# A change to a kernel

A Trainium2 kernel in Tile. Each change is traced through the code before it is run; then its result is given, and at the end why.

## The inputs

From the reference program:

~~~python
D_MODEL = 1024
BATCH = 1
SEQ = 256
DEPTH = 2
CHUNK = 64
N_A_LAYERS = max(1, DEPTH // 2)
N_B_LAYERS = DEPTH - N_A_LAYERS
GLA_HEADS = 4
GLA_DK = D_MODEL // 2 // GLA_HEADS
GLA_DV = D_MODEL // GLA_HEADS
GLA_GATE_RANK = 16
GLA_GATE_TAU = 16.0
GLA_HK = GLA_HEADS * GLA_DK
GLA_HV = GLA_HEADS * GLA_DV
GLA_IN = 2 * GLA_HK + 2 * GLA_HV + GLA_GATE_RANK
DIFF_HEADS = 8
DIFF_DH = D_MODEL // (2 * DIFF_HEADS)
DIFF_DV = 2 * DIFF_DH
DIFF_QK = DIFF_HEADS * DIFF_DH
Q_BLOCK = 128
REL_BUCKETS = 32
REL_MAX_DIST = 128
MOE_GROUPS = 4
MOE_EXPERTS_PER_GROUP = 4
MOE_EXPERTS = MOE_GROUPS * MOE_EXPERTS_PER_GROUP
MOE_TOPK = 2
MOE_FF = D_MODEL // 2
DEEPNORM_ALPHA = (2.0 * DEPTH) ** 0.25
DEEPNORM_BETA = (8.0 * DEPTH) ** -0.25
LN_EPS = 1e-5
NEG_INF = -1e30
D_CONV = 256
CONV_GROUPS = 4
CONV_WIDTH = 3
D_GMLP = 256
GMLP_HEADS = 4
GMLP_HEAD_DIM = D_GMLP // GMLP_HEADS
GMLP_CHUNK = 128
HEAD_DIM = 64
NSA_HEADS = 8
NSA_KV_HEADS = 2
NSA_GROUP = NSA_HEADS // NSA_KV_HEADS
def setup_inputs(seed=0):
    out = dict(first_inputs(seed))
    for name, value in second_inputs(seed + 1).items():
        if name != "x":
            out[name + "_2"] = value
    return out
def setup_inputs(seed=0):
    import zlib
    import numpy as np
    out = dict(_drawn_inputs(seed))
    spreads = {}
    factors = {'b_lam_k1': 8.0, 'b_lam_q2': 8.0, 'b_g_sub': 3.939, 'ck_b1_2': 2.935}
    for name, (base, spread) in spreads.items():
        noise = np.random.default_rng([zlib.crc32(name.encode()), seed]).standard_normal(out[name].shape)
        drawn = base * np.exp(spread * noise) if base else spread * noise
        out[name] = jnp.asarray(drawn.astype(out[name].dtype))
    for name, factor in factors.items():
        out[name] = (out[name] * factor).astype(out[name].dtype)
    return out
~~~

## The kernel

This version passes the check below. Parts that the changes do not touch are left out, as marked.

~~~python
import math
from contextlib import ExitStack
import concourse.bass as bass
import concourse.tile as tile
from concourse import mybir
from concourse.masks import make_identity
from concourse._compat import with_exitstack
F32 = mybir.dt.float32
F32R = mybir.dt.float32r
I32 = mybir.dt.int32
AF = mybir.ActivationFunctionType
ALU = mybir.AluOpType
AX = mybir.AxisListType.X
PSUM = bass.MemoryType.PSUM
DRAM = bass.MemoryType.DRAM
P = 128
T = 256
D = 1024
NK = D // P
# ... lines 20 to 23 left out
UNIT = 2048
# ... lines 25 to 36 left out
def block_kernel(ctx: ExitStack, tc: tile.TileContext, A: dict, out: bass.AP, stop=None, cap=CAP):
    nc = tc.nc
    V, S, G, PE = nc.vector, nc.scalar, nc.gpsimd, nc.tensor
    def pool(stack, **kw):
        return stack.enter_context(tc.tile_pool(**kw))
    def phase_pool(stack, name, bufs=1):
        return pool(stack, name=name, bufs=bufs, reuse_waits="tile")
    const = pool(ctx, name="const", bufs=1)
    stream = pool(ctx, name="stream", bufs=1)
    base = pool(ctx, name="base", bufs=1)
    tiny = pool(ctx, name="tiny", bufs=2)
    psum = pool(ctx, name="psum", bufs=2, space=PSUM)
    dram = pool(ctx, name="dram", bufs=1, space=DRAM)
    uid = [0]
    def nm(s):
        uid[0] += 1
        return f"{s}_{uid[0]}"
    def ps(tag):
        return psum.tile([P, 512], F32, tag=tag, name=nm(tag), bufs=4 if tag == "acc" else 2)
    next_unit = [0]
    behind = []
    def unit():
        u = next_unit[0]
        next_unit[0] += 1
        if u == 0:
            r = first
        else:
            r = stream.tile([P, UNIT], F32, tag="raw", name=f"raw{u}", bufs=RAW)
# ... lines 65 to 77 stand in the diff
        PE.matmul(o, ll, rh, start=False, stop=stop)
    def split(hi, lo, src):
        return [S.copy(hi, src), V.tensor_tensor(lo, src, hi, op=ALU.subtract)]
    def row_bcast(eng, dst, src, offset, n):
        eng.dma_start(dst, bass.AP(tensor=src.tensor, offset=src.offset + offset, ap=[[0, dst.shape[0]], [1, n]]))
    x32 = base.tile([P, NK, T], F32, tag="x32", name="x32_0")
    first = stream.tile([P, UNIT], F32, tag="raw", name="raw0", bufs=RAW)
    for q in range(2):
        nc.sync.dma_start(x32[:, q * 4:q * 4 + 4, :], A["xT"][:, q * 4:q * 4 + 4, :])
        nc.sync.dma_start(first[:, q * 1024:q * 1024 + 1024], A["wts"][0][:, q * 1024:q * 1024 + 1024])
    ident = const.tile([P, P], F32, name="ident")
    make_identity(nc, ident)
    io = const.tile([P, P], F32, name="io")
    G.iota(io, pattern=[[1, P]], base=1, channel_multiplier=0, allow_small_or_imprecise_dtypes=True)
    jp = const.tile([P, P], F32, name="jp")
    G.iota(jp, pattern=[[1, P]], base=0, channel_multiplier=-1, allow_small_or_imprecise_dtypes=True)
    mhalf = const.tile([P, 8], F32, name="mhalf")
    G.memset(mhalf, -0.5)
    rev = const.tile([P, 4], F32, name="rev")
    for i in range(4):
        G.memset(rev[:, i:i + 1], 4.0 - i)
    upper = const.tile([P, P], F32, name="upper")
    V.tensor_scalar(upper, jp, 0.0, None, op0=ALU.is_gt)
    ones = const.tile([P, P], F32, name="ones")
    G.memset(ones, 1.0)
    lower64 = const.tile([P, P], F32, name="lower64")
    V.tensor_scalar(lower64, jp, 0.0, None, op0=ALU.is_lt)
    V.memset(lower64[64:128, 0:64], 0.0)
# ... lines 106 to 110 left out
    V.tensor_scalar(mask_ge, jp, 0.0, None, op0=ALU.is_ge)
# ... lines 112 to 115 left out
    for qb in range(2):
        G.iota(cmp_end[:, qb], pattern=[[16, 15]], base=31 - qb * P, channel_multiplier=-1,
               allow_small_or_imprecise_dtypes=True)
    cmp_neg = const.tile([P, 2, 15], F32, name="cmp_neg")
    V.tensor_scalar(cmp_neg, cmp_end, 0.0, NEG, op0=ALU.is_gt, op1=ALU.mult)
    cmp_01 = const.tile([P, 2, 15], F32, name="cmp_01")
    V.tensor_scalar(cmp_01, cmp_end, 0.0, None, op0=ALU.is_le)
    base_e = const.tile([P, 4], F32, name="base_e")
    G.memset(base_e, math.e)
    def load_router(layer):
        rw = const.tile([P, NK, 20], F32, tag="route_w", name=nm("route_w"))
        rb = const.tile([P, 20], F32, tag="route_b", name=nm("route_b"))
        tc.keep_in_program_order(S.dma_start(rw, A["route_w"][layer]))
        row_bcast(S, rb, A["route_b"], layer * 20, 20)
        return rw, rb
    def rsqrt(dst, var, n):
        t = tiny.tile([P, 4], F32, tag="rs", name=nm("rs"), bufs=4)
        V.tensor_scalar(t[:, :n], var, EPS, None, op0=ALU.add)
        G.tensor_tensor(dst, t[:, :n], mhalf[:, :n], op=ALU.pow)
    ax = base.tile([P, 2, D], F32, name="ax")
    def new_pair():
        return (base.tile([P, NK, T], F32R, tag="xh", name=nm("xh")),
                base.tile([P, NK, T], F32R, tag="xl", name=nm("xl")))
    ln_idx = [0]
    def load_gb():
        i = ln_idx[0]
        ln_idx[0] += 1
        gb = base.tile([P, 2, D], F32, tag="gb", name=nm("gb"))
        row_bcast(S, gb.rearrange("p a b -> p (a b)"), A["lnp"], i * 2 * D, 2 * D)
        return gb
# ... lines 146 to 153 stand in the diff
            if self.accs is not None:
                for h in range(2):
                    sl = slice(h * 512, (h + 1) * 512)
                    V.scalar_tensor_tensor(r[:, sl], self.accs[tb][h], self.scale, r[:, sl],
                                           op0=ALU.mult, op1=ALU.add)
            st = tiny.tile([P, 2, 6], F32, tag="bst", name=nm("bst"))
            mv = tiny.tile([P, 2], F32, tag="mv", name=nm("mv"))
            rs = tiny.tile([P, 1], F32, tag="rstd", name=nm("rstd"))
            for h in range(2):
                V.bn_stats(st[:, h, :], r[:, h * 512:(h + 1) * 512])
            V.bn_aggr(mv, st.rearrange("p a b -> p (a b)"))
            rsqrt(rs, mv[:, 1:2], 1)
# ... lines 166 to 172 stand in the diff
                pt = ps("acc")
                for i in range(4):
                    k = q * 4 + i
                    PE.transpose(pt[:, i * P:(i + 1) * P], r[:, k * P:(k + 1) * P], ident)
                last = put((slice(None), slice(q * 4, q * 4 + 4), slice(tb * P, tb * P + P)),
                    pt.rearrange("p (a b) -> p a b", a=4))
            return last
    def ln_to_T(ln):
# ... lines 181 to 187 stand in the diff
    def check_stop(name):
        if stop == name:
            for tb in range(2):
                nc.sync.dma_start(out[0, tb * P:(tb + 1) * P, :], ax[:, tb, :])
            raise Stop()
    def mm_B(o, x, u, cb, tb=None):
        wh, wl = u
        ts_ = slice(0, T) if tb is None else slice(tb * P, tb * P + P)
        for k in range(NK):
            s = slice(k * 256 + cb * P, k * 256 + cb * P + P)
            mm3(o[:, ts_], wh[:, s], wl[:, s], x[0][:, k, ts_], x[1][:, k, ts_], k == 0, k == NK - 1)
    def mm_A(o, x, u, tb, half=None):
        wh, wl = u
        ts_ = slice(tb * P, tb * P + P)
        n = 256 if half is None else 512
        for kk in range(UNIT // n):
            k = kk + (4 * half if half else 0)
            s = slice(kk * n, kk * n + n)
            mm3(o[:, :n], x[0][:, k, ts_], x[1][:, k, ts_], wh[:, s], wl[:, s], k == 0, k == NK - 1)
    def out_proj(y, us, tb, accs):
        ts_ = slice(tb * P, tb * P + P)
        for n, (wh, wl) in enumerate(us):
            for kb in range(2):
                k = n * 2 + kb
                for h in range(2):
                    s = slice(kb * 1024 + h * 512, kb * 1024 + h * 512 + 512)
                    mm3(accs[h], y[0][:, k, ts_], y[1][:, k, ts_], wh[:, s], wl[:, s], k == 0, k == NK - 1)
    def rows_to_T(r, y, tb, k0, nk, tags):
        for q in range(0, nk, 4):
# ... lines 217 to 220 left out
            sl = (slice(None), slice(k0 + q, k0 + q + n), slice(tb * P, tb * P + P))
            split(y[0][sl], y[1][sl], pt[:, :n * P].rearrange("p (a b) -> p a b", a=n))
    def gla():
        with ExitStack() as st:
            c = phase_pool(st, "gla")
            w = phase_pool(st, "glaw", 2)
            x = new_pair()
            for q in range(4):
                sl = (slice(None), slice(q * 2, q * 2 + 2), slice(None))
                split(x[0][sl], x[1][sl], x32[sl])
# ... lines 231 to 239 left out
            pk = [ps("acc"), ps("acc")]
# ... lines 241 to 243 left out
            pl = ps("ma")
            for k in range(NK):
                PE.matmul(pl[:16, :T], wlr[:, k, :], x32[:, k, :], start=k == 0, stop=k == NK - 1)
            S.copy(lrT[0:16, :], pl[:16, :T])
            v = c.tile([P, 2, D], F32, name="v")
            def values(h):
                us = [unit(), unit()]
                po = [ps("ma"), ps("mb")]
# ... lines 252 to 258 left out
            y = c.tile([P, 2, D], F32, name="y")
            zs = y[:, 0, :].rearrange("p (a b) -> p a b", a=2)
            t = y[:, 1, :].rearrange("p (a b) -> p a b", a=2)
            for tb in range(2):
                z = ps("acc")
# ... lines 264 to 271 left out
            for tb in range(2):
                after = ps("acc")
# ... lines 274 to 277 left out
            pd = ps("acc")
# ... lines 279 to 286 left out
            for i in range(2):
                u = unit()
                for cb in range(2):
                    o = ps(("ma", "mb")[cb])
# ... lines 291 to 293 left out
            tc.keep_in_program_order(S.dma_start(ax, A["x"].rearrange("o (t p) d -> p (o t) d", p=P)))
            for tb in range(2):
                S.mul(ax[:, tb, :], ax[:, tb, :], ALPHA)
            gn = c.tile([P, D], F32, name="gn")
            row_bcast(S, gn, A["a_g_norm"], 0, D)
            gb = load_gb()
            sg = c.tile([P, 2, D], F32, name="sg")
# ... lines 301 to 303 left out
            def norm(tb):
                ss = tiny.tile([P, 4], F32, tag="ss", name=nm("ss"))
                rs = tiny.tile([P, 4], F32, tag="rs4", name=nm("rs4"))
                for h in range(4):
                    sl = slice((h % 2) * 256, (h % 2) * 256 + 256)
                    scr = w.tile([P, 256], F32, tag="scr", name=nm("scr"))
                    S.activation(scr, po[tb][h // 2][:, sl], AF.Square, scale=1.0 / 16.0, accum_out=ss[:, h:h + 1])
                rsqrt(rs, ss, 4)
                V.tensor_tensor(sg[:, tb, :], sg[:, tb, :], gn, op=ALU.mult)
                for h in range(4):
                    sl = slice((h % 2) * 256, (h % 2) * 256 + 256)
                    V.scalar_tensor_tensor(y[:, tb, h * 256:(h + 1) * 256], po[tb][h // 2][:, sl], rs[:, h:h + 1],
                                           sg[:, tb, h * 256:(h + 1) * 256], op0=ALU.mult, op1=ALU.mult)
            for ch in range(4):
                tb, half = divmod(ch, 2)
                pt = slice(half * 64, half * 64 + 64)
                if half == 0:
                    po[tb] = [ps("acc"), ps("acc")]
                cur = w.tile([P, 4, 256], F32, tag="state", name=nm("state"))
                for hp in range(2):
                    pkv = ps(("ma", "mb")[hp])
# ... lines 325 to 330 left out
                    else:
                        for i in range(2):
                            h = hp * 2 + i
                            V.scalar_tensor_tensor(cur[:, h, :], prev[:, h, :], dec[:, h, ch:ch + 1],
                                                   pkv[:, i * 256:(i + 1) * 256], op0=ALU.mult, op1=ALU.add)
                o = ps("acc")
                for hf in range(2):
                    mm_A(o, x, ur[half * 2 + hf], tb, hf)
                S.activation(sg[:, tb, half * 512:(half + 1) * 512], o, AF.Silu)
                for h in range(4):
                    PE.matmul(po[tb][h // 2][pt, (h % 2) * 256:(h % 2) * 256 + 256],
                              qT[:, h, ch * 64:(ch + 1) * 64], cur[:, h, :], start=True, stop=True)
                prev = cur
                if half == 1:
                    norm(tb)
            yT = new_pair()
            us = [unit() for _ in range(4)]
            accs = []
            for tb in range(2):
                rows_to_T(y[:, tb, :], yT, tb, 0, NK, ("ma", "mb"))
                accs.append([ps("acc"), ps("acc")])
                out_proj(yT, us, tb, accs[tb])
            return LN(gb, accs), scratch, router
    def moe(layer, ln, wr, rb):
        XX = new_pair()
        xT = base.tile([P, NK, T], F32, tag="x32", name=nm("x32"))
        Xr = [[t[:, tb * 4:(tb + 1) * 4, :].rearrange("p a b -> p (a b)") for tb in range(2)] for t in XX]
        with ExitStack() as st:
            c = phase_pool(st, f"moe{layer}")
            w = phase_pool(st, f"moew{layer}", 2)
            sel_iota = io
            if cap != P:
                sel_iota = c.tile([P, P], F32, name="sel_iota")
                V.tensor_copy(sel_iota, io)
                V.memset(sel_iota[:, cap:], -1.0)
            oh = c.tile([P, 2, 4], F32, name="oh")
# ... lines 367 to 372 stand in the diff
                V.tensor_tensor(eq, eq, rev, op=ALU.mult)
                V.reduce_max(m, eq, axis=AX)
                V.tensor_scalar(eq, eq, m, None, op0=ALU.is_equal)
            routed = {}
            def route(tb):
                pl = ps("ma")
                for k in range(NK):
                    PE.matmul(pl[:, :20], xT[:, k, tb * P:(tb + 1) * P], wr[:, k, :], start=k == 0, stop=k == NK - 1)
                lg = c.tile([P, 20], F32, name=nm("lg"))
                V.tensor_tensor(lg, pl[:, :20], rb, op=ALU.add)
                gmax = c.tile([P, 1], F32, name=nm("gmax"))
                V.reduce_max(gmax, lg[:, 0:4], axis=AX)
                first_max(oh[:, tb, :], lg[:, 0:4], gmax)
                pp = ps("mb")
                for t in range(tb + 1):
                    PE.matmul(pp[:, 0:4], upper if t == tb else ones, oh[:, t, :], start=t == 0, stop=t == tb)
                V.scalar_tensor_tensor(posp[:, tb, :], pp[:, 0:4], 1.0, oh[:, tb, :], op0=ALU.add, op1=ALU.mult)
                routed[tb] = (lg, gmax)
            def slots(tb, g):
                return V.tensor_scalar(Pm[:, tb, g, :], sel_iota, posp[:, tb, g:g + 1], None, op0=ALU.is_equal)
            def weigh(tb):
                lg, gmax = routed[tb]
                def t4(s):
                    return c.tile([P, 4], F32, name=nm(s))
                def t1(s):
                    return c.tile([P, 1], F32, name=nm(s))
                o = oh[:, tb, :]
                ge, gs, es, pr, tmp = t4("ge"), t1("gs"), t4("es"), t4("pr"), c.tile([P, 4, 4], F32, name=nm("tmp"))
                V.tensor_scalar(ge, lg[:, 0:4], gmax, None, op0=ALU.subtract)
                V.tensor_tensor(tmp, lg[:, 4:20].rearrange("p (g e) -> p g e", g=4),
                                o[:, :, None].to_broadcast([P, 4, 4]), op=ALU.mult)
                V.reduce_sum(es, tmp.rearrange("p g e -> p e g"), axis=AX)
                emax, ss = t1("emax"), t1("es_s")
                V.reduce_max(emax, es, axis=AX)
                V.tensor_scalar(pr, es, emax, None, op0=ALU.subtract)
                for a, t in ((ge, gs), (pr, ss)):
                    G.tensor_tensor(a, base_e, a, op=ALU.pow)
                    V.reduce_sum(t, a, axis=AX)
                    V.reciprocal(t, t)
                V.tensor_scalar(pr, pr, ss, None, op0=ALU.mult)
                m1, m2, oh1, oh2, pr2 = t1("m1"), t1("m2"), t4("oh1"), t4("oh2"), t4("pr2")
                V.reduce_max(m1, pr, axis=AX)
                first_max(oh1, pr, m1)
                V.scalar_tensor_tensor(pr2, oh1, -2.0, pr, op0=ALU.mult, op1=ALU.add)
                V.reduce_max(m2, pr2, axis=AX)
                first_max(oh2, pr2, m2)
                V.tensor_tensor(oh1, oh1, oh2, op=ALU.add)
                V.tensor_tensor(m1, m1, m2, op=ALU.add)
                V.reciprocal(m1, m1)
                V.tensor_tensor(gs, gs, m1, op=ALU.mult)
                V.tensor_tensor(pr, pr, oh1, op=ALU.mult)
# ... lines 424 to 448 stand in the diff
                                PE.matmul(p[:, j * P:(j + 1) * P], Xr[i][tb][:, k * P:(k + 1) * P], Pg(tb),
                                          start=tb == 0, stop=tb == 1)
                        dst = res[i][:, q * 4:q * 4 + 4, :].rearrange("p a b -> p (a b)")
                        if i == 0:
                            S.copy(dst, p)
# ... lines 454 to 471 stand in the diff
                    PE.transpose(p[:, i * P:(i + 1) * P], h[:, i * P:(i + 1) * P], ident)
                return hidden_parts(p)
# ... lines 474 to 481 stand in the diff
                    ycur[0] = [ps("acc"), ps("acc")]
                for n in range(2):
                    dh, dl = unit()
                    for fb in range(2):
                        f = n * 2 + fb
                        for half in range(2):
# ... lines 488 to 495 stand in the diff
                    wh, wl = us[half] if us else unit()
                    for kk in range(4):
                        k = half * 4 + kk
                        s = slice(kk * 512, kk * 512 + 512)
                        mm3(o, xg[0][:, k, :], xg[1][:, k, :], wh[:, s], wl[:, s], k == 0, k == NK - 1)
                return o
            def prepare(g):
                Pg = lambda tb: Pm[:, tb, g, :]
                if g:
                    for tb in range(2):
                        slots(tb, g)
# ... lines 507 to 513 stand in the diff
                    behind[:] = [act, slots(tb, 0)]
                split(Xr[0][tb], Xr[1][tb], r)
            gb = load_gb()
            nxt = prepare(0)
            pend = None
            for e in range(16):
                g = e // 4
                if e % 4 == 0:
                    xg, Pg = nxt
                pg_ = GU(xg, "ma", None if e else u0)
                if e == 0:
# ... lines 525 to 530 stand in the diff
                if pend:
                    hT = hidden_T(pend[1])
                sgt = w.tile([P, 512], F32, tag="sg", name=nm("sg"))
                S.activation(sgt, pg_, AF.Silu)
                pu_ = GU(xg, "mb")
                h = w.tile([P, 512], F32, tag="h", name=nm("h"))
                V.scalar_tensor_tensor(h, sgt, cs[:, e % 4:e % 4 + 1], pu_, op0=ALU.mult, op1=ALU.mult)
                if pend:
                    down(pend[0], *hT, pend[2])
# ... lines 540 to 554 stand in the diff
                    Pf = c.tile([P, 2, P], F32R, tag="Pf", name=nm("Pf"))
                    io2 = w.tile([P, P], F32, tag="h", name=nm("io2"))
                    V.tensor_scalar(io2, io, float(cap), None, op0=ALU.add)
# ... lines 558 to 566 stand in the diff
                    for e in range(g * 4, g * 4 + 4):
                        gu = []
                        for which in range(2):
                            o = ps(("ma", "mb")[which])
                            src = (A["moe_w_gate"], A["moe_w_up"])[which]
                            for k in range(NK):
                                wt = c.tile([P, D], F32, tag="wt", name=nm("wt"))
                                nc.sync.dma_start(wt[:, :512], src[layer, e, k * P:(k + 1) * P, :])
                                PE.matmul(o, x32g[:, k, :], wt[:, :512], start=k == 0, stop=k == NK - 1)
                            gu.append(o)
                        sgt = w.tile([P, 512], F32, tag="sg", name=nm("sg"))
                        S.activation(sgt, gu[0], AF.Silu)
                        h = w.tile([P, 512], F32, tag="h", name=nm("h"))
                        V.scalar_tensor_tensor(h, sgt, cs[:, e % 4:e % 4 + 1], gu[1], op0=ALU.mult, op1=ALU.mult)
                        p = ps("ma")
                        for i in range(4):
                            PE.transpose(p[:, i * P:(i + 1) * P], h[:, i * P:(i + 1) * P], ident)
                        hT = w.tile([P, 4, P], F32, tag="sg", name=nm("hTf"))
                        V.tensor_copy(hT.rearrange("p a b -> p (a b)"), p)
                        for f in range(4):
                            wt = c.tile([P, D], F32, tag="wt", name=nm("wt"))
                            nc.sync.dma_start(wt, A["moe_w_down"][layer, e, f * P:(f + 1) * P, :])
# ... lines 589 to 596 stand in the diff
        tab, oneh = c[:, 0:8], c[:, 512:896]
        tabb = c[:, 1024:2048].rearrange("p (h q) -> p h q", h=8)
        tc.keep_in_program_order(S.dma_start(tab, A["rel_table"]))
        S.dma_start(oneh, A["buckets"])
        V.tensor_copy(tabb, tab[:, :, None].to_broadcast([32, 8, P]))
        for half in range(2):
            rr = base.tile([P, 4, 384], F32, tag="x32", name=nm("rr"))
            for i in range(4):
                p = ps(("ma", "mb")[i % 2])
                PE.matmul(p[:, :384], tabb[:, half * 4 + i, :], oneh, start=True, stop=True)
                S.copy(rr[:, i, :], p[:, :384])
            S.dma_start(scratch[:, half * 4:half * 4 + 4, :], rr)
        return scratch
    def diff(scratch, ln):
        x, ln_step = ln_to_T(ln)
        with ExitStack() as st:
            c = phase_pool(st, "diff")
            w = phase_pool(st, "diffw", 2)
            Tb = c.tile([P, 8, 256], F32, name="Tb")
            S.dma_start(Tb, bass.AP(tensor=scratch.tensor, offset=scratch.offset + 127,
                                    ap=[[8 * 384 - 1, P], [384, 8], [1, 256]]))
            V.memset(Tb[0:64, :, 192:256], NEG)
            lm = c.tile([P, 4, 64], F32, name="lm")
            for i, n in enumerate(("b_lam_q1", "b_lam_k1", "b_lam_q2", "b_lam_k2")):
                row_bcast(S, lm[:, i, :], A[n], 0, 64)
            lsum = c.tile([P, 2], F32, name="lsum")
            for i in range(2):
                lsc = w.tile([P, 64], F32, tag="lsc", name=nm("lsc"))
# ... lines 625 to 629 left out
            V.tensor_scalar(lam, lam, LAMBDA_INIT, None, op0=ALU.add)
# ... lines 631 to 635 left out
            v = c.tile([P, 2, D], F32, name="v")
            def proj_v(h, lead=None):
                us = [unit(), unit()]
                for tb in range(2):
                    if lead:
                        lead(tb)
                    o = ps("acc")
# ... lines 643 to 646 left out
            def proj_qk(i, j, cb, u):
                o = ps("acc")
# ... lines 649 to 655 left out
            def scores(h, qb):
                blk, off = divmod(h, 2)
                hs = slice(off * 64, off * 64 + 64)
# ... lines 659 to 663 left out
                p = ps("ma")
# ... lines 665 to 667 left out
                for i in range(2):
                    V.scalar_tensor_tensor(pr[:, i, :nk], p[:, i * 256:i * 256 + nk], 0.125, bias,
                                           op0=ALU.mult, op1=ALU.add)
                V.reduce_max(mx, pr[:, :, :nk], axis=AX)
# ... lines 672 to 681 left out
            def weights_T(h, qb):
                pr = prs.pop((h, qb))
                pt = ps("mb")
# ... lines 685 to 693 left out
            def fill_v(tb):
                if tb == 0:
                    held["v"] = [unit(), unit()]
                o = ps("acc")
# ... lines 698 to 702 left out
            gb = load_gb()
# ... lines 704 to 714 left out
            accs = []
            for qb in range(2):
                pos_ = [ps("ma"), ps("mb")]
# ... lines 718 to 721 left out
                for hq in range(2):
                    ss = tiny.tile([P, 4], F32, tag="ss", name=nm("ss"))
                    rs = tiny.tile([P, 4], F32, tag="rs4", name=nm("rs4"))
# ... lines 725 to 728 left out
                    rsqrt(rs, ss, 4)
                    for i in range(4):
                        h = hq * 4 + i
                        V.scalar_tensor_tensor(y[:, qb, h * P:(h + 1) * P], pos_[hq][:, i * P:(i + 1) * P],
                                               rs[:, i:i + 1], gsub, op0=ALU.mult, op1=ALU.mult)
                rows_to_T(y[:, qb, :], yT, qb, 0, NK, ("acc",))
                accs.append([ps("acc"), ps("acc")])
                out_proj(yT, us, qb, accs[qb])
            return LN(gb, accs), router
    def ffn(ln):
        x, ln_step = ln_to_T(ln)
        with ExitStack() as st:
            w = phase_pool(st, "ffn", 2)
            nf = 2 * FF_PAIRS
            def h_pair(f):
                return (w.tile([P, T], F32R, tag="hh", name=nm("hh"), bufs=4),
                        w.tile([P, T], F32R, tag="hl", name=nm("hl"), bufs=4))
            def down(f, hT, dw, tb):
                fb = f % 2
                for h in range(2):
                    s = slice(fb * 1024 + h * 512, fb * 1024 + h * 512 + 512)
                    mm3(accs[tb][h], hT[0][:, tb * P:(tb + 1) * P], hT[1][:, tb * P:(tb + 1) * P],
                        dw[0][:, s], dw[1][:, s], f == 0, f == nf - 1)
            def rows_gu(ug, uu, tb):
                pg, pu = ps("ma"), ps("mb")
# ... lines 754 to 760 left out
            def rows_T(h, hTs, tb, tag):
                pt = ps(tag)
                ts_ = slice(tb * P, tb * P + P)
                for fb in range(2):
                    PE.transpose(pt[:, fb * P:(fb + 1) * P], h[:, fb * P:(fb + 1) * P], ident)
                for fb in range(2):
                    split(hTs[fb][0][:, ts_], hTs[fb][1][:, ts_], pt[:, fb * P:(fb + 1) * P])
            ug, uu = unit(), unit()
            hs = []
            for tb in range(2):
                ln_step(tb)
                hs.append(rows_gu(ug, uu, tb))
            gb = load_gb()
            accs = [[ps("acc") for _ in range(2)] for _ in range(2)]
            hTs = [h_pair(0), h_pair(1)]
            dw = unit()
            for tb in range(2):
                rows_T(hs[tb], hTs, tb, ("ma", "mb")[tb])
            todo = [(fb, hTs[fb], dw) for fb in range(2)]
            for pair in range(1, FF_PAIRS - 1):
                ug, uu = unit(), unit()
                dw = None
                for fb in range(2):
                    f = pair * 2 + fb
                    pg, pu = ps("ma"), ps("mb")
# ... lines 786 to 791 left out
                    hT = h_pair(f)
                    split(hT[0], hT[1], h)
                    if dw is None:
                        dw = unit()
                    todo.append((f, hT, dw))
                    while len(todo) > 1:
                        a = todo.pop(0)
                        for tb in range(2):
                            down(*a, tb)
# ... lines 801 to 804 left out
            for tb in range(2):
                h = rows_gu(ug, uu, tb)
                while todo:
                    a = todo.pop(0)
                    for t in range(2):
                        down(*a, t)
                rows_T(h, hTs, tb, ("ma", "mb")[tb])
                for fb in range(2):
                    down(f + fb, hTs[fb], dw, tb)
            return LN(gb, accs, 0.5)
    def mixer(l, ln):
        x, ln_step = ln_to_T(ln)
        with ExitStack() as st:
            c = phase_pool(st, f"mix{l}")
            w = phase_pool(st, f"mixw{l}", 2)
            w1 = []
            for i in range(2):
                w1.append(base.tile([P, 16, P], F32, tag=("x32", "gb")[i], name=nm("w1")))
# ... lines 823 to 832 left out
            split(glw[0][:, :, 0:24], glw[1][:, :, 0:24], wgl)
# ... lines 834 to 845 left out
            for tb in range(2):
                ln_step(tb)
                o = ps("ma")
                mm_A(o, x, uv, tb)
                S.copy(vv[:, tb, :], o[:, :256])
                o = ps("mb")
# ... lines 852 to 856 left out
            for i in range(2):
                o = ps(("ma", "mb")[i])
# ... lines 859 to 867 left out
                kxs.append(kx)
# ... lines 869 to 871 left out
            for i in range(2):
                o = ps("acc")
                mm_B(o, x, uu, i)
                S.activation(uT[:, i, :], o[:, :T], AF.Gelu_apprx_tanh)
                p = ps("acc")
# ... lines 877 to 879 left out
                V.tensor_tensor(b1, p[:, 30:31], pcol[:, 32 + i:33 + i], op=ALU.add)
                hci = c.tile([P, 30], F32, name=f"hc{i}")
                S.activation(hci, p[:, :30], AF.Gelu_apprx_tanh, bias=b1)
                hc.append(hci)
            gt = c.tile([P, 2, 8, 3], F32, name="gt")
            p = ps("acc")
# ... lines 886 to 889 left out
            p = ps("acc")
            for tb in range(2):
                PE.transpose(p[:, tb * 32:(tb + 1) * 32], gT[:, tb * P:(tb + 1) * P], ident[0:32, 0:32])
            V.tensor_scalar(gt.rearrange("p t h b -> p t (h b)"),
                            p[:, :64].rearrange("p (t e) -> p t e", t=2)[:, :, 0:24], 0.5, 0.5,
                            op0=ALU.mult, op1=ALU.add)
            for tb in range(2):
                bst = tiny.tile([P, 6], F32, tag="bst1", name=nm("bst1"))
                mv = tiny.tile([P, 2], F32, tag="mv", name=nm("mv"))
                rs = tiny.tile([P, 1], F32, tag="rstd", name=nm("rstd"))
                V.bn_stats(bst, vg[:, tb, :])
                V.bn_aggr(mv, bst)
                rsqrt(rs, mv[:, 1:2], 1)
                V.scalar_tensor_tensor(vg[:, tb, :], vg[:, tb, :], mv[:, 0:1], gmb[:, 0, :],
                                       op0=ALU.subtract, op1=ALU.mult)
                V.scalar_tensor_tensor(vg[:, tb, :], vg[:, tb, :], rs, gmb[:, 1, :], op0=ALU.mult, op1=ALU.add)
            kT = c.tile([P, 2, T], F32, name="kT")
            u = unit()
            for cb in range(2):
                o = ps("acc")
# ... lines 910 to 912 left out
            p = ps("ma")
# ... lines 914 to 918 left out
            p = ps("mb")
# ... lines 920 to 926 left out
            for i in range(2):
                u = unit()
                for cb in range(2):
                    o = ps("acc")
# ... lines 931 to 935 left out
            def fill_conv(i, cb):
                if cb == 0:
                    held["u"] = unit()
                o = ps("acc")
# ... lines 940 to 942 left out
            def fill_gmlp():
                for hp in range(2):
                    p = ps("acc")
# ... lines 946 to 950 left out
                    V.tensor_tensor(yb[:, hp, :].rearrange("p (c q) -> p c q", c=2),
                                    p[:, :T].rearrange("p (c q) -> p c q", c=2),
                                    bsb[:, hp, None, :].to_broadcast([P, 2, P]), op=ALU.add)
# ... lines 954 to 957 left out
            def cmp_scores(qb):
# ... lines 959 to 961 left out
                for g in range(2):
                    pc = ps("ma")
                    for r in range(4):
                        PE.matmul(pc[:, r * 15:r * 15 + 15], qT[g * 64:(g + 1) * 64, r, qb * P:(qb + 1) * P],
                                  kcT[g * 64:(g + 1) * 64, :], start=True, stop=True)
                    V.scalar_tensor_tensor(sc[:, g * 4:g * 4 + 4, :],
                                           pc[:, :60].rearrange("p (a b) -> p a b", a=4), 0.125,
                                           cmp_neg[:, qb, None, :].to_broadcast([P, 4, 15]),
                                           op0=ALU.mult, op1=ALU.add)
                m8 = tiny.tile([P, 8], F32, tag="m8", name=nm("m8"))
                V.reduce_max(m8, sc, axis=AX)
# ... lines 973 to 975 left out
                V.reduce_sum(s8, sc, axis=AX)
# ... lines 977 to 981 left out
            def cmp_T(cp):
                pt = ps("mb")
# ... lines 984 to 993 left out
            def scores(n):
# ... lines 995 to 1001 left out
                p = ps("ma")
# ... lines 1003 to 1005 left out
                V.scalar_tensor_tensor(pr3, p.rearrange("p (a b) -> p a b", a=per), 0.125,
                                       mask_causal[:, None, 256 - nk:].to_broadcast([P, per, nk]),
                                       op0=ALU.mult, op1=ALU.add)
                V.reduce_max(mx[:, :per], pr3, axis=AX)
# ... lines 1010 to 1017 left out
            def weights_T(n):
                pr = prs.pop(n)
                pt = ps("mb")
# ... lines 1021 to 1026 left out
            def values(n):
# ... lines 1028 to 1030 left out
                if qb not in oacc:
                    oacc[qb] = ps("acc")
# ... lines 1033 to 1042 left out
            orow = base.tile([P, 2, 512], F32, tag="x32", name=nm("orow"))
            gb = load_gb()
            mix = {}
            def rows_out(qb):
                S.copy(orow[:, qb, :], oacc[qb])
                rows_to_T(orow[:, qb, :], mix["yT"], qb, 4, 4, ("mb",))
            def convolve():
# ... lines 1050 to 1052 left out
                for cb in range(2):
                    cw = lambda i: pcol[:, 34 + cb * 3 + i:35 + cb * 3 + i]
                    V.tensor_scalar(ya[:, cb, :], ha[:, cb, :], cw(2), None, op0=ALU.mult)
                    V.scalar_tensor_tensor(ya[:, cb, 1:], ha[:, cb, :T - 1], cw(1), ya[:, cb, 1:],
                                           op0=ALU.mult, op1=ALU.add)
                    V.scalar_tensor_tensor(ya[:, cb, 2:], ha[:, cb, :T - 2], cw(0), ya[:, cb, 2:],
                                           op0=ALU.mult, op1=ALU.add)
                V.tensor_tensor(ya, ya, ba, op=ALU.mult)
                yT = mix["yT"] = new_pair()
                split(yT[0][:, 0:2, :], yT[1][:, 0:2, :], ya)
                split(yT[0][:, 2:4, :], yT[1][:, 2:4, :], yb)
            cps = [cmp_scores(0)]
            NS = len(steps)
            for n in range(NS + 3):
                if n < NS:
                    scores(n)
                if n == 2:
                    cps.append(cmp_scores(1))
                if fills:
                    fills.pop(0)()
                if n in (1, 4):
                    cTs.append(cmp_T(cps[len(cTs)]))
# ... lines 1075 to 1078 left out
                if n == 7:
# ... lines 1080 to 1082 left out
                    accs = [[ps("acc"), ps("acc")]]
                    out_proj(mix["yT"], us, 0, accs[0])
            rows_out(1)
            accs.append([ps("acc"), ps("acc")])
            out_proj(mix["yT"], us, 1, accs[1])
            return LN(gb, accs)
# ... lines 1089 to 1112 left out
        for tb in range(2):
# ... lines 1114 to 1117 left out
def _layout(inputs):
    import numpy as np
    g = {k: np.asarray(v) for k, v in inputs.items()}
    def cols(w):
        n = w.shape[1] // 256
        return w.reshape(8, P, n, 256).transpose(2, 1, 0, 3).reshape(n, P, UNIT)
    def halves(w):
        n = w.shape[1] // 512
        return w.reshape(2, 4, P, n, 512).transpose(3, 0, 2, 1, 4).reshape(2 * n, P, UNIT)
    def rows(w):
        n = w.shape[0] // 256
        return w.reshape(n, 2, P, 1024).transpose(0, 2, 1, 3).reshape(n, P, UNIT)
# ... lines 1130 to 1133 left out
    def moe(l):
# ... lines 1135 to 1137 left out
        for e in range(16):
            units.extend([gw[e], uw[e]])
            if e:
                units.append(dw[e - 1])
        units.append(dw[15])
# ... lines 1143 to 1146 left out
    units.append(wv[0:2])
    for j in range(2):
        for p_ in parts:
            units.append(p_[j:j + 1])
    units += [wv[2:4], rows(g["b_w_out"][0])]
    moe(1)
    def ffn(n, l):
        gw, uw = cols(g[f"ffn{n}_gate_2"][l]), cols(g[f"ffn{n}_up_2"][l])
        dw = rows(g[f"ffn{n}_down_2"][l])
        units.append(np.stack([gw, uw, dw], 1).reshape(-1, P, UNIT))
    for l in range(2):
# ... lines 1158 to 1160 left out
        for s in (np.concatenate([w[:, 2176:2304], w[:, 2432:2560]], 1), w[:, 1024:1280],
# ... lines 1162 to 1164 left out
            units.append(cols(s))
        units.append(rows(g["w_out_2"][l]))
        ffn(2, l)
    flat = np.empty((N_UNITS, P, UNIT), np.float32)
    at = 0
# ... lines 1170 to 1215 left out
def kernel(**inputs):
# ... lines 1217 to 1223 left out
    out = nc.dram_tensor("out_0_dram", (1, T, D), F32, kind="ExternalOutput").ap()
# ... lines 1225 to 1228 left out
~~~

## The check

Each version is built for the chip and then run in the instruction-level simulator with its race detector on. The run must end, and the outputs must be finite and agree with the reference within bounds. A version can fail by a data race, a semaphore race, a deadlock, NaN or inf, wrong values, a read of memory that it has not written, or a refusal by the build. The simulator fills memory that was never written with NaN and refuses most reads of bytes that still belong to an earlier tile. Tile gives a tile its slot at its first write; tiles of one tag take their slots in the order in which the code first writes them, while other ready work may be reordered; a deadlock over slots is found when the kernel is built. The race detector takes semaphore waits and drains, with what follows from them, as order. Queue order serves between TensorE's matmuls and transposes, except in the row-tile case below; on another engine it does not order a compute instruction's write after an earlier compute instruction's read, whatever the distance. It also counts as data races, when nothing orders them, two engines on one PSUM bank and 32-partition quadrant, reads included; two matmuls from different row tiles of one tiling mode into one bank and quadrant; and two Pool instructions in which different Q7 cores both read or both write the same 16 partitions, the cores being counted from each operand's start partition. A wait on an engine's compute instruction covers its earlier compute instructions. Most reads of SBUF or PSUM bytes last written under another tensor's name are refused, padding included.

## Change 1, to the kernel above

~~~diff
--- before.py
+++ after.py
@@ -65,13 +65,17 @@
             nc.sync.dma_start(r, A["wts"][u])
         hi = stream.tile([P, UNIT], F32R, tag="hi", name=f"hi{u}", bufs=HL)
         lo = stream.tile([P, UNIT], F32R, tag="lo", name=f"lo{u}", bufs=HL)
-        with ExitStack() as st:
-            for ins in behind:
-                st.enter_context(tc.issue_after(ins.ins))
-            for c in range(2):
-                s = slice(c * UNIT // 2, (c + 1) * UNIT // 2)
-                split(hi[:, s], lo[:, s], r[:, s])
+        for c in range(2):
+            s = slice(c * UNIT // 2, (c + 1) * UNIT // 2)
+            for ins in split(hi[:, s], lo[:, s], r[:, s]):
+                queue_behind(ins)
         return hi, lo
+    def queue_behind(ins):
+        for b in behind:
+            if b.ins.engine == ins.ins.engine:
+                tc.add_manual_dep(ins.ins, b.ins.name,
+                                  mybir.DependencyInfo(mybir.DependencyClass.NoSync, mybir.DependencyReason.DATA),
+                                  reason="issue order")
     def mm3(o, lh, ll, rh, rl, start, stop):
         PE.matmul(o, lh, rh, start=start, stop=False)
         PE.matmul(o, lh, rl, start=False, stop=False)
@@ -146,8 +150,14 @@
     class LN:
         def __init__(self, gb, accs=None, scale=1.0):
             self.gb, self.accs, self.scale = gb, accs, scale
+            self.last = None
         def rows(self, tb):
-            with tc.high_priority():
+            if tb:
+                with tc.issue_after(self.last.ins):
+                    return self._high(tb)
+            return self._high(tb)
+        def _high(self, tb):
+            with tc.high_priority(200):
                 return self._rows(tb)
         def _rows(self, tb):
             r = ax[:, tb, :]
@@ -166,7 +176,8 @@
             for h in range(2):
                 sl = slice(h * 512, (h + 1) * 512)
                 V.scalar_tensor_tensor(r[:, sl], r[:, sl], mv[:, 0:1], self.gb[:, 0, sl], op0=ALU.subtract, op1=ALU.mult)
-                V.scalar_tensor_tensor(r[:, sl], r[:, sl], rs, self.gb[:, 1, sl], op0=ALU.mult, op1=ALU.add)
+                self.last = V.scalar_tensor_tensor(r[:, sl], r[:, sl], rs, self.gb[:, 1, sl],
+                                                   op0=ALU.mult, op1=ALU.add)
             return r
         def transposed(self, tb, r, put):
             for q in range(2):
@@ -181,7 +192,7 @@
         pair = new_pair()
         def step(tb):
             r = ln.rows(tb)
-            with tc.high_priority():
+            with tc.high_priority(200):
                 behind[:] = ln.transposed(tb, r, lambda sl, p: split(pair[0][sl], pair[1][sl], p))
             S.mul(r, r, ALPHA)
         return pair, step
@@ -367,6 +378,8 @@
             posp = c.tile([P, 2, 4], F32, name="posp")
             Pm = c.tile([P, 2, 4, P], F32R, name="Pm")
             comb = c.tile([P, 2, 4, 4], F32, name="comb")
+            cnt = c.tile([P, 1], F32, name="cnt")
+            cnti = c.tile([P, 1], I32, name="cnti")
             def first_max(eq, val, mx):
                 m = tiny.tile([P, 1], F32, tag="fm", name=nm("fm"))
                 V.tensor_scalar(eq, val, mx, None, op0=ALU.is_equal)
@@ -424,25 +437,25 @@
                 V.tensor_scalar(pr, pr, gs, None, op0=ALU.mult)
                 V.tensor_tensor(comb[:, tb], o[:, :, None].to_broadcast([P, 4, 4]),
                                 pr[:, None, :].to_broadcast([P, 4, 4]), op=ALU.mult)
-            def group_weights(Pg, g, tag):
-                p = ps("acc")
+            def group_weights(Pg, g, tag, bank="acc"):
+                p = ps(bank)
                 for tb in range(2):
                     PE.matmul(p[:, 0:4], Pg(tb).bitcast(F32), comb[:, tb, g, :], start=tb == 0, stop=tb == 1)
                 cs = w.tile([P, 4], F32, tag="cs" + tag, name=nm("cs"))
                 V.tensor_copy(cs, p[:, 0:4])
                 return cs
-            def group_PT(Pg, tag):
-                p = ps("acc")
+            def group_PT(Pg, tag, bank="acc"):
+                p = ps(bank)
                 for tb in range(2):
                     PE.transpose(p[:, tb * P:(tb + 1) * P], Pg(tb).bitcast(F32), ident)
                 PT = w.tile([P, T], F32R, tag="PT" + tag, name=nm("PT"))
                 S.copy(PT, p[:, :T])
                 return PT
-            def gather(Pg):
+            def gather(Pg, banks=("acc", "acc")):
                 res = [w.tile([P, NK, P], F32R, tag=f"xg{i}", name=nm("xg")) for i in range(2)]
                 for q in range(2):
                     for i in range(2):
-                        p = ps("acc")
+                        p = ps(banks[i])
                         for j in range(4):
                             k = q * 4 + j
                             for tb in range(2):
@@ -454,18 +467,28 @@
                         else:
                             V.tensor_copy(dst, p)
                 return res
-            def scatter(PT, yacc):
-                yhl = base.tile([P, 2, D], F32R, tag="x32", name=nm("yhl"))
-                yh, yl = yhl[:, 0, :], yhl[:, 1, :]
+            def y_parts(yacc, yh, yl):
                 for h in range(2):
-                    split(yh[:, h * 512:(h + 1) * 512], yl[:, h * 512:(h + 1) * 512], yacc[h])
+                    sl = slice(h * 512, (h + 1) * 512)
+                    split(yh[:, sl], yl[:, sl], yacc[h])
+                return yh, yl
+            def y_tile():
+                t = base.tile([P, 2, D], F32R, tag="x32", name=nm("yhl"))
+                return t[:, 0, :], t[:, 1, :]
+            def scatter(PT, yh, yl, banks=("acc", "acc")):
+                res = []
+                for tb in range(2):
+                    res.append([ps(banks[h]) for h in range(2)])
+                    for h in range(2):
+                        sl = slice(h * 512, (h + 1) * 512)
+                        PE.matmul(res[tb][h], PT[:, tb * P:(tb + 1) * P], yh[:, sl], start=True, stop=False)
+                        PE.matmul(res[tb][h], PT[:, tb * P:(tb + 1) * P], yl[:, sl], start=False, stop=True)
+                return res
+            def add(res):
                 for tb in range(2):
                     for h in range(2):
-                        p = ps("acc")
                         sl = slice(h * 512, (h + 1) * 512)
-                        PE.matmul(p, PT[:, tb * P:(tb + 1) * P], yh[:, sl], start=True, stop=False)
-                        PE.matmul(p, PT[:, tb * P:(tb + 1) * P], yl[:, sl], start=False, stop=True)
-                        V.tensor_tensor(ax[:, tb, sl], ax[:, tb, sl], p, op=ALU.add)
+                        V.tensor_tensor(ax[:, tb, sl], ax[:, tb, sl], res[tb][h], op=ALU.add)
             def hidden_T(h):
                 p = ps("acc")
                 for i in range(4):
@@ -474,8 +497,9 @@
             def hidden_parts(p):
                 hh = w.tile([P, 4, P], F32R, tag="hh", name=nm("hh"))
                 hl = w.tile([P, 4, P], F32R, tag="hl", name=nm("hl"))
-                split(hh.rearrange("p a b -> p (a b)"), hl.rearrange("p a b -> p (a b)"), p)
+                hidden_last[:] = split(hh.rearrange("p a b -> p (a b)"), hl.rearrange("p a b -> p (a b)"), p)
                 return hh, hl
+            hidden_last = []
             ycur = [None]
             def down(e, hh, hl, PT):
                 if e % 4 == 0:
@@ -488,8 +512,8 @@
                             s = slice(fb * 1024 + half * 512, fb * 1024 + half * 512 + 512)
                             mm3(ycur[0][half], hh[:, f, :], hl[:, f, :], dh[:, s], dl[:, s],
                                 e % 4 == 0 and f == 0, e % 4 == 3 and f == 3)
-                if e % 4 == 3:
-                    scatter(PT, ycur[0])
+                if e % 4 == 3 and PT is not None:
+                    add(scatter(PT, *y_parts(ycur[0], *y_tile())))
             def GU(xg, tag, us=None):
                 o = ps(tag)
                 for half in range(2):
@@ -507,7 +531,7 @@
                 return gather(Pg), Pg
             u0 = [unit(), unit()]
             for tb in range(2):
-                with tc.high_priority():
+                with tc.high_priority(200):
                     r = ln.rows(tb)
                     act = ln.transposed(tb, r, lambda sl, p: S.copy(xT[sl], p))
                     route(tb)
@@ -525,6 +549,11 @@
                     for tb in range(2):
                         weigh(tb)
                         S.mul(ax[:, tb, :], ax[:, tb, :], ALPHA)
+                    pc = ps("acc")
+                    for tb in range(2):
+                        PE.matmul(pc[:, 0:4], ones, oh[:, tb, :], start=tb == 0, stop=tb == 1)
+                    V.reduce_max(cnt, pc[:, 0:4], axis=AX)
+                    V.tensor_copy(cnti, cnt)
                 if e % 4 == 0:
                     cs = group_weights(Pg, g, "")
                     PT = group_PT(Pg, "")
@@ -540,15 +569,10 @@
                 if e % 4 == 3 and g < 3:
                     nxt = prepare(g + 1)
                 pend = (e, h, PT)
-            down(15, *hidden_T(pend[1]), pend[2])
-            behind.clear()
-            pc = ps("ma")
-            for tb in range(2):
-                PE.matmul(pc[:, 0:4], ones, oh[:, tb, :], start=tb == 0, stop=tb == 1)
-            cnt = c.tile([P, 1], F32, name="cnt")
-            V.reduce_max(cnt, pc[:, 0:4], axis=AX)
-            cnti = c.tile([P, 1], I32, name="cnti")
-            V.tensor_copy(cnti, cnt)
+            hT = hidden_T(pend[1])
+            down(15, *hT, None)
+            behind[:] = hidden_last
+            y = y_parts(ycur[0], *y_tile())
             n_max = nc.values_load(cnti[0:1, 0:1], min_val=0, max_val=T)
             with tc.If(n_max > cap):
                 for g in range(4):
@@ -558,9 +582,9 @@
                     for tb in range(2):
                         V.tensor_scalar(Pf[:, tb, :], io2, posp[:, tb, g:g + 1], None, op0=ALU.is_equal)
                     Pg = lambda tb: Pf[:, tb, :]
-                    xg = gather(Pg)
-                    cs = group_weights(Pg, g, "f")
-                    PT = group_PT(Pg, "f")
+                    xg = gather(Pg, ("ma", "mb"))
+                    cs = group_weights(Pg, g, "f", "ma")
+                    PT = group_PT(Pg, "f", "mb")
                     x32g = c.tile([P, NK, P], F32, tag="x32g", name=nm("x32g"))
                     V.tensor_tensor(x32g, xg[0].bitcast(F32), xg[1].bitcast(F32), op=ALU.add)
                     yacc = [ps("acc"), ps("acc")]
@@ -589,8 +613,10 @@
                             for half in range(2):
                                 PE.matmul(yacc[half], hT[:, f, :], wt[:, half * 512:(half + 1) * 512],
                                           start=e % 4 == 0 and f == 0, stop=e % 4 == 3 and f == 3)
-                    scatter(PT, yacc)
-        return LN(gb)
+                    t = [w.tile([P, D], F32R, tag=f"xg{i}", name=nm("yf")) for i in range(2)]
+                    add(scatter(PT, *y_parts(yacc, *t), ("ma", "mb")))
+            accs = scatter(pend[2], *y)
+        return LN(gb, accs)
     def rel_bias():
         scratch = dram.tile([P, 8, 384], F32, name="bias_dram")
         c = base.tile([32, 2048], F32, tag="gb", name="relb")
~~~

### Trace

1. Hunks in order.
- unit(): `tc.issue_after` is replaced by `queue_behind`, a NoSync `add_manual_dep` per split instruction on the same engine.
- LN: `self.last` added; `rows(1)` is wrapped in `issue_after(self.last.ins)`; `high_priority(200)`.
- _rows: the second `scalar_tensor_tensor` is stored in `self.last`.
- ln_to_T: priority argument.
- moe: `cnt`, `cnti` declared earlier in pool `c`.
- group_weights, group_PT, gather: the PSUM tag becomes a parameter.
- scatter is split into `y_parts`, `y_tile` (tag "x32"), `scatter`, `add`.
- hidden_parts records `hidden_last`.
- down: scatter is skipped when `PT is None`.
- moe start: priority argument.
- e == 0: the count `pc` moves here, tag "acc".
- Tail: `y` is split before the If; `behind` holds `hidden_last`.
- If body: gather, weights, PT on "ma"/"mb".
- If end: `t` on tags xg0/xg1; the last scatter moves after the If and returns as `LN(gb, accs)`.

2. Direction of the manual edge. The call is `add_manual_dep(ins.ins, b.ins.name, ...)`, with parameters named `from_inst, to_inst.name`. `b` was traced before `ins`. If the edge made `b` follow `ins`, a cycle could form: `split` of a unit needs an "hi" slot freed by matmuls that need x, which `b` writes. `issue_after(ins)` is described as adding an edge "to `ins` from each instruction the block traces", and it queues those behind `ins`. In that wording "from" is the later instruction. The new call has the later instruction as from and `b` as to, the same direction.

3. Stale `behind`. `behind.clear()` is gone, and `hidden_last` (one ScalarE copy, one VectorE subtract of moe's expert 15) stays. Which units see it? In `diff`, `proj_v` calls `unit()` before `lead(tb)` resets `behind`; in `ffn`, `ug, uu = unit(), unit()` precede `ln_step`. These are traced after `tc.If`, while `hidden_last` lies before it. The edge points backwards in program order, and `hidden_last` needs nothing that these units' splits supply, so it forms no cycle. Whether the builder accepts an edge across the If is not in the printed lines. `hidden_last[:]` is assigned inside a closure, and the list exists before the first `hidden_T` call at e = 1.

4. `self.last`. `rows(0)` always runs before `rows(1)` in `ln_step` and in the moe loop, so `self.last` is set. The caller near line 1113 is left out, but it loops `for tb in range(2)`. The edges cover only VectorE instructions of tb 1 behind the last one of tb 0, which depends only on tb 0 data.

5. "acc" slots (4) in the main loop, groups 0 to 2. At e = 4: `ycur` holds 2 slots; `group_weights`, `group_PT`, `hidden_T` each take one and are released by a copy at once. `down(3)` then runs `y_parts`, whose splits read both `ycur` tiles and free them. `scatter` takes four tiles res[0][0..1], res[1][0..1]. Two slots are free and two wait on the splits, which depend only on the last down matmuls and the "x32" slot. The readers in `add` come later but free nothing that the scatter matmuls need. `pu_` on "mb" has been read by the `h` instruction, traced before `down`. The next "acc" tile is `hidden_T` at e = 5, waiting on `add`, which needs only res and `ax`. The chain ends.

6. The count at e == 0. `pc` is on "acc" with no `ycur` live. `oh[:, 0]` and `oh[:, 1]` are written by `route(tb)` before the loop. The group is `start=tb == 0, stop=tb == 1` in its own bank. `reduce_max` writes `cnt`, and `tensor_copy` casts it into SBUF `cnti`; `values_load` reads it much later under the same name.

7. Tag "x32" across the If. `xT` is last read by `route(1)`; each yhl of groups 0 to 2 is freed by its scatter. The last yhl is written by `y_parts` before the If and read after it. Does the body allocate "x32"? It now uses `t` on xg0/xg1, and `x32g` has its own tag in `c`. With one slot in `base`, no second claimant exists inside, so no deadlock arises there. `rel_bias` uses "x32" outside moe.

8. `pend[2]` across the If. It is PT of group 3, tag "PT"; the body uses "PTf". The name `PT` is rebound in the body, but `pend` keeps the old tile. `cs` likewise uses "csf". The final scatter is inside the ExitStack, so the pool `w` is still open.

9. PSUM in the If body, g = 0. `ycur` was freed by `y_parts` before it. gather: q0 ma, mb; q1 ma, mb, two slots each, each copied out. group_weights takes ma, group_PT takes mb, both freed by a copy. `yacc` holds two "acc". Per expert: gu on ma and mb, `p` on the second ma slot. scatter: res[0] = ma, mb; res[1] = ma, mb: exactly two of each tag, the pool's `bufs=2`. All earlier ma/mb tiles are read by then (`hT` copy, `h`). `add` frees all four before the gather of g = 1.

10. The tiles `t`. Shape [P, 1024] F32R is 4096 bytes; xg is [P, 8, 128] F32R, also 4096, so the tag does not grow. Two slots per tag: main xg of group 3 is last read by GU at e = 15. In the body the xg are read only by the `x32g` add, then `t` takes the other slot, fully written by two 512-column splits, and is read by scatter. `y_parts(yacc, *t)` slices `yh[:, sl]` on a 2-D tile, which fits.

11. Values. Before: ax = ALPHA·x + y0 + y1 + y2 + y3 + overflow, then `LN(gb)`. Now y3 arrives through `accs[tb][h]` with `scale=1.0`: `_rows` computes accs·1 + r over `h*512`, matching res[tb][h]. Only the order of the additions differs. `Pf` uses `posp`, and `group_weights` uses `comb`, both unchanged.

12. Four "acc" tiles handed to the next phase. In `ffn`: `ln_step(tb)` reads accs[tb] first, then `transposed` takes "acc"; rows(0) frees two slots before the transposes need one. In `diff`: `lead(0)` likewise; `pt` q0 and q1 are freed by their splits, and `o = ps("acc")` takes one of those while accs[1] holds two. gla returns four such tiles to moe already, but here the count itself closes it: 2 held plus 2 cycling. Lines 625 to 635 of `diff`, before `proj_v`, are left out.

13. Scheduling of those four tiles. Their first writes follow the If block in program order; the first writes of one tag keep code order, so they come after `yacc` and claim no slot inside the block. The units prefetched by the next phase depend on `hidden_last` only by issue order.

14. Space: `cnt`, `cnti` only moved, `t` shares tags, no growth.

15. Weighing. No step ends in a fault. The open items are the builder's handling of the cross-If edge (step 3) and the argument to `high_priority`. The riskiest new access is `scatter(pend[2], *y)` reading yhl and PT after the If; it is closed by `t = [w.tile([P, D], F32R, tag=f"xg{i}", ...)]`, which keeps "x32" unclaimed in the body. The version is expected to pass.

Verdict before the run: it passes the check (chance of passing: 75 in 100).

### Result

The version passed the check.

## Why change 1 passed

A near version deadlocked:

~~~text
DeadlockException: Deadlock detected!
Tile gb_833_5609 (needed by I-5610, InstDMACopy from kernel.py::86) is waiting for a slot of tag 'gb' of pool 'base' (bufs=1); all of that tag's slots are held by gb_101_1087.
Tile acc_319_3687 (needed by I-3627, BassTileConditionalBlock from kernel.py::572) is waiting for a slot of tag 'acc' of pool 'psum' (bufs=4); only 2 of that tag's slots are held (by acc_287_3252, acc_288_3253), but this control-flow block can't start until as many are free as its body uses.
[cut]
~~~

From that version to this one:

~~~diff
--- before.py
+++ after.py
@@ -468,9 +468,13 @@
                             V.tensor_copy(dst, p)
                 return res
-            def scatter(PT, yacc, banks=("acc", "acc")):
-                yhl = base.tile([P, 2, D], F32R, tag="x32", name=nm("yhl"))
-                yh, yl = yhl[:, 0, :], yhl[:, 1, :]
+            def y_parts(yacc, yh, yl):
                 for h in range(2):
-                    split(yh[:, h * 512:(h + 1) * 512], yl[:, h * 512:(h + 1) * 512], yacc[h])
+                    sl = slice(h * 512, (h + 1) * 512)
+                    split(yh[:, sl], yl[:, sl], yacc[h])
+                return yh, yl
+            def y_tile():
+                t = base.tile([P, 2, D], F32R, tag="x32", name=nm("yhl"))
+                return t[:, 0, :], t[:, 1, :]
+            def scatter(PT, yh, yl, banks=("acc", "acc")):
                 res = []
                 for tb in range(2):
@@ -510,5 +514,5 @@
                                 e % 4 == 0 and f == 0, e % 4 == 3 and f == 3)
                 if e % 4 == 3 and PT is not None:
-                    add(scatter(PT, ycur[0]))
+                    add(scatter(PT, *y_parts(ycur[0], *y_tile())))
             def GU(xg, tag, us=None):
                 o = ps(tag)
@@ -568,5 +572,6 @@
             hT = hidden_T(pend[1])
             down(15, *hT, None)
-            behind.clear()
+            behind[:] = hidden_last
+            y = y_parts(ycur[0], *y_tile())
             n_max = nc.values_load(cnti[0:1, 0:1], min_val=0, max_val=T)
             with tc.If(n_max > cap):
@@ -609,6 +614,7 @@
                                 PE.matmul(yacc[half], hT[:, f, :], wt[:, half * 512:(half + 1) * 512],
                                           start=e % 4 == 0 and f == 0, stop=e % 4 == 3 and f == 3)
-                    add(scatter(PT, yacc, ("ma", "mb")))
-            accs = scatter(pend[2], ycur[0])
+                    t = [w.tile([P, D], F32R, tag=f"xg{i}", name=nm("yf")) for i in range(2)]
+                    add(scatter(PT, *y_parts(yacc, *t), ("ma", "mb")))
+            accs = scatter(pend[2], *y)
         return LN(gb, accs)
     def rel_bias():
~~~

The tightest place is the "acc" tag at `tc.If(n_max > cap)`. The rule comes from the message: a control-flow block "can't start until as many are free as its body uses".

In the near version `down(15, *hT, None)` left both `ycur[0]` tiles unread until `accs = scatter(pend[2], ycur[0])`, which stands after the If. The message shows two of the four "acc" slots held, by acc_287_3252 and acc_288_3253, likely that pair. Their release lay behind the block, and the block would not start with two free, so the build found a cycle. The 'gb' line is likely a later phase waiting behind it. How many slots the builder reserves for the body is not printed; the message implies more than two, although each `yacc` pair takes two.

The passing version closes this with `y = y_parts(ycur[0], *y_tile())` before the If: the splits read both tiles into SBUF, so all four slots come free. That move keeps the single "x32" slot held across the block. The near version's `scatter` allocated `yhl` on "x32" inside the body; the new `t = [w.tile([P, D], F32R, tag=f"xg{i}", ...)]` removes that claim, 4096 bytes per partition as the gathered tiles. A version without it: not run.

On a chip. No chip run of this version is shown, and a pass in the simulator leaves that open.

The trace in hindsight. Step 9 decided it: "`ycur` was freed by `y_parts` before it", with step 7 on "x32". The trace counted live tiles trip by trip and did not state the up-front slot rule; step 15 ranked "x32" as the riskiest access, while the near run broke on "acc". One slip: step 12 counts lines 625 to 635 of `diff` as left out, but line 630 is printed; it touches no "acc" slot. The result settles two doubts: the builder accepts `high_priority(200)` and the NoSync edges to `hidden_last`. Step 2 inferred the edge direction from wording; steps 4 and 12 rested on left-out lines.

To carry over. When a change moves a reader from before a `tc.If` to after it, list per tag the tiles still held across the block and check that the tags the body allocates have their slots freed by instructions before the block.
